# A change to a kernel

A Trainium2 kernel in Tile for eight cores. Each change is traced through the code before it is run; then its result is given, and at the end why.

## The inputs

From the reference program:

~~~python
D_MODEL = 1024
BATCH = 1
SEQ = 512
DEPTH = 1
CONV_WIDTH = 1024
CONV_K = 3
MLSTM_HEADS = 8
MLSTM_DQK = 128
MLSTM_DV = 128
MLSTM_CHUNK = 64
MLSTM_QK_W = MLSTM_HEADS * MLSTM_DQK
MLSTM_V_W = MLSTM_HEADS * MLSTM_DV
RMS_EPS = 1e-6
N_BRANCHES = 2
N_EXPERTS = 64
N_GROUPS = 8
TOPK_GROUPS = 4
GROUP_SCORE_TOPK = 2
TOP_K = 8
D_EXPERT = 256
D_SHARED = 256
ROUTED_SCALE = 2.5
PLE_DIM = 256
ALPHA = (2 * DEPTH) ** 0.25
BETA = (8 * DEPTH) ** -0.25
LN_EPS = 1e-5
IN_WIDTH = 3 * CONV_WIDTH + 2 * MLSTM_QK_W + 2 * MLSTM_V_W + 2 * MLSTM_HEADS + N_BRANCHES * D_MODEL
kernel_name = 'hybrid_conv_mlstm_moe_deepnorm'
_drawn_inputs = setup_float32
def setup_float32(seed: int = 0) -> dict:
    key = jax.random.key(0)
    ks = jax.random.split(key, 32)
    def nrm(k, shape, scale):
        return jax.random.normal(k, shape, jnp.float32) * scale
    H = MLSTM_HEADS
    return {
        'x': nrm(ks[0], (BATCH, SEQ, D_MODEL), 1.0),
        'p': nrm(ks[1], (DEPTH, BATCH, SEQ, PLE_DIM), 1.0),
        'w_in': nrm(ks[2], (DEPTH, D_MODEL, IN_WIDTH), D_MODEL ** -0.5),
        'conv_w': nrm(ks[3], (DEPTH, CONV_K, CONV_WIDTH), CONV_K ** -0.5),
        'b_igate': nrm(ks[4], (DEPTH, H), 0.1),
        'b_fgate': jnp.linspace(3.0, 6.0, H, dtype=jnp.float32)[None, :] + nrm(ks[5], (DEPTH, H), 0.1),
        'mlstm_norm_g': 1.0 + nrm(ks[6], (DEPTH, MLSTM_V_W), 0.02),
        'w_branch_a': nrm(ks[7], (DEPTH, CONV_WIDTH, D_MODEL), BETA * CONV_WIDTH ** -0.5),
        'w_branch_b': nrm(ks[8], (DEPTH, MLSTM_V_W, D_MODEL), BETA * MLSTM_V_W ** -0.5),
        'w_out': nrm(ks[9], (DEPTH, D_MODEL, D_MODEL), BETA * D_MODEL ** -0.5),
        'ln1_g': 1.0 + nrm(ks[10], (DEPTH, D_MODEL), 0.02),
        'ln1_b': nrm(ks[11], (DEPTH, D_MODEL), 0.02),
        'w_router': nrm(ks[12], (DEPTH, D_MODEL, N_EXPERTS), D_MODEL ** -0.5),
        'router_bias': nrm(ks[13], (DEPTH, N_EXPERTS), 0.01),
        'w_exp_gate': nrm(ks[14], (DEPTH, N_EXPERTS, D_MODEL, D_EXPERT), D_MODEL ** -0.5),
        'w_exp_up': nrm(ks[15], (DEPTH, N_EXPERTS, D_MODEL, D_EXPERT), D_MODEL ** -0.5),
        'w_exp_down': nrm(ks[16], (DEPTH, N_EXPERTS, D_EXPERT, D_MODEL), BETA * D_EXPERT ** -0.5),
        'w_sh_gate': nrm(ks[17], (DEPTH, D_MODEL, D_SHARED), D_MODEL ** -0.5),
        'w_sh_up': nrm(ks[18], (DEPTH, D_MODEL, D_SHARED), D_MODEL ** -0.5),
        'w_sh_down': nrm(ks[19], (DEPTH, D_SHARED, D_MODEL), BETA * D_SHARED ** -0.5),
        'w_ple_gate': nrm(ks[20], (DEPTH, D_MODEL, D_MODEL), D_MODEL ** -0.5),
        'w_ple_proj': nrm(ks[21], (DEPTH, PLE_DIM, D_MODEL), BETA * PLE_DIM ** -0.5),
        'ln2_g': 1.0 + nrm(ks[22], (DEPTH, D_MODEL), 0.02),
        'ln2_b': nrm(ks[23], (DEPTH, D_MODEL), 0.02),
    }
def setup_float32(seed=0):
    import zlib
    import numpy as np
    out = dict(_drawn_inputs(seed))
    spreads = {}
    factors = {'b_igate': 64.0, 'mlstm_norm_g': 4.488, 'ln2_g': 7.997, 'ln2_b': 8.225}
    for name, (base, spread) in spreads.items():
        noise = np.random.default_rng([zlib.crc32(name.encode()), seed]).standard_normal(out[name].shape)
        drawn = base * np.exp(spread * noise) if base else spread * noise
        out[name] = __import__('jax').numpy.asarray(drawn.astype(out[name].dtype))
    for name, factor in factors.items():
        out[name] = (out[name] * factor).astype(out[name].dtype)
    return out
def setup_inputs():
    return {k: jnp.asarray(v).astype(jnp.bfloat16) for k, v in setup_float32(0).items()}
~~~

## The kernel

This version passes the check below. Parts that the changes do not touch are left out, as marked.

~~~python
from concourse import mybir
import concourse.bass as bass
from concourse.libnrt import CoreAddress, get_dma_mask_from_physical, logical_to_physical_core_id
ACT = mybir.ActivationFunctionType
ALU = mybir.AluOpType
BF = mybir.dt.bfloat16
F32 = mybir.dt.float32
ALPHA = 2.0 ** 0.25
N_CORES = 8
CAP = 32
LIMIT = CAP
WINDOW = 4000
WOUT_TOP, BEFORE_MX, BEFORE_X1, AFTER_X1 = 7, 2, 7, 3
def input_shard_spec():
    sh = ("core_a", "core_b", "hbm")
    return {
        "conv_w": (None, None, sh),
        "b_igate": (None, sh),
        "b_fgate": (None, sh),
        "mlstm_norm_g": (None, sh),
        "w_branch_a": (None, None, sh),
        "w_branch_b": (None, None, sh),
# ... lines 23 to 31 left out
def kernel(tc, ins, outs):
    nc = tc.nc
    out = outs[0]
    G = [list(range(N_CORES))]
    pid = nc.sync.partition_id()
    vpid = nc.vector.partition_id()
    def sync_dep(later, earlier, why):
        tc.add_manual_dep(
            later.ins,
            earlier.ins.name,
            mybir.DependencyInfo(mybir.DependencyClass.Sync, mybir.DependencyReason.DATA),
            reason=why,
        )
    with tc.sbuf_pool(name="sb", bufs=1) as sb, tc.psum_pool(name="ps", bufs=8) as psp, tc.manual_schedule():
        def ps(shape, dt=F32, name="ps"):
            return psp.tile(shape, dt, name=name, tag="ps")
        pools = {"cur": sb}
        def P(shape, dt, name, tag=None):
            return sb.tile(shape, dt, name=name, tag=tag or name)
        mixctx = tc.sbuf_pool(name="mix", bufs=1)
        pools["cur"] = mixctx.__enter__()
        def T(shape, dt, name, tag=None, bufs=None):
            kw = {"bufs": bufs} if bufs else {}
            return pools["cur"].tile(shape, dt, name=name, tag=tag or name, **kw)
# ... lines 56 to 62 left out
        Q, K, O, CI, CO, CV, M0, M1, V = range(9)
        col = {CI: 0, CO: 1024, CV: 2048, Q: 3072, K: 4096, V: 5120, O: 6144, M0: 7184, M1: 8208}
        def load_win(b):
            nc.sync.dma_start(
                out=wvg[:, :, 0:128] if b == V else win[:, b],
                in_=ins["w_in"][0, :, bass.ds(pid * 128 + col[b], 128)].rearrange("(k p) c -> p k c", p=128),
            )
# ... lines 70 to 90 left out
        lnp = {}
        def load_ln(nm):
            lnp[nm] = P([128, 512], BF, nm)
            for f in range(2):
                load(lnp[nm][64 * f:64 * f + 64, :], ins[nm][0, 512 * f:512 * f + 512].partition_broadcast(64))
        chain = []
        behind, pending = [], []
        window = [WINDOW]
        def load(out, in_, ns=120):
            d = nc.sync.dma_start(out=out, in_=in_)
            if pending:
                sync_dep(d, pending.pop(), "leave the queue to the exchange")
            total = ns
            for before, ns_before in reversed(chain):
                if total + ns_before > window[0]:
                    sync_dep(d, before, "keep few loads in flight")
                    break
                total += ns_before
            chain.append((d, ns))
# ... lines 110 to 113 left out
        wout = P([128, 8, 1024], BF, "wout", tag="big16")
        def load_wout(qs):
            for q in qs:
                load(wout[:, q], ins["w_out"][0, 128 * q:128 * q + 128], 790)
# ... lines 118 to 132 left out
        wpg = P([128, 8, 128], BF, "wpg")
        wsgu = P([128, 2, 8, 32], BF, "wsgu")
# ... lines 135 to 139 left out
        for e in range(8):
            for dst, src in ((wg, "w_exp_gate"), (wu, "w_exp_up"), (wd, "w_exp_down")):
                for h in range(2):
                    if dst is wd:
                        todo.append((wd[:, e, h], ins[src][0, e, 128 * h:128 * h + 128]))
                    else:
                        todo.append((dst[:, e, 4 * h:4 * h + 4], ins[src][0, e].rearrange("(p k) c -> p k c", k=8)[:, 4 * h:4 * h + 4]))
        def load_experts(n):
            for _ in range(min(n, len(todo))):
                d, src = todo.pop(0)
                load(d, src, 790)
        marks = P([1, 8], F32, "marks")
        def mark(after=None):
            behind.append(after or nc.gpsimd.memset(marks[:, len(behind) % 8:len(behind) % 8 + 1], 0.0))
            pending.append(behind[-1])
        ident = P([128, 128], BF, "ident")
        identf = P([128, 128], F32, "identf")
# ... lines 157 to 165 left out
        warm_in = P([128, 512], BF, "warm_in")
# ... lines 167 to 186 left out
        nc.vector.scalar_tensor_tensor(out=alphaI[:, 1, :], in0=identf[:], scalar=ALPHA, in1=alphaI[:, 0, :], op0=ALU.mult, op1=ALU.subtract)
        def warm(n, cols=512):
            p = ps([128, 512], name="warm")
            for _ in range(n):
                nc.tensor.matmul(out=p[:, 0:cols], lhsT=ident[:], rhs=warm_in[:, 0:cols], start=True, stop=True)
        warm(5)
        def bcast(dst, src, stream=0, **kw):
            with tc.collective(replica_groups=G, shared_outs=[dst], sems=1, stream=stream) as cc:
                inc = cc.remote_dma_broadcast_einops(dst, src, remote_sem=cc.sems[0], **kw)
                cc.wait_inc(cc.sems[0], inc, acquire=[dst])
        xT = T([128, 8, 512], BF, "xT", tag="b8b")
        bgf = T([128, 2], F32, "bgf")
# ... lines 199 to 236 left out
        po = ps([128, 4, 128])
        def zo(i):
            for k in range(8):
                nc.tensor.matmul(out=po[:, i, :], lhsT=xT[:, k, 128 * i:128 * i + 128], rhs=win[:, O, k, :], start=(k == 0), stop=(k == 7))
# ... lines 241 to 257 left out
        nc.scalar.copy(ogt[:], po[:])
        def zT(b):
            p = ps([128, 512])
            for k in range(8):
                nc.tensor.matmul(out=p[:], lhsT=win[:, b, k, :], rhs=xT[:, k, :], start=(k == 0), stop=(k == 7))
            return p
# ... lines 264 to 267 left out
        D = []
# ... lines 269 to 287 left out
        pco = ps([128, 512])
        def part(p, b, ks):
            for k in ks:
                nc.tensor.matmul(out=p[:], lhsT=win[:, b, k, :], rhs=xT[:, k, :], start=(k == 0), stop=(k == 7))
        part(pco, CO, range(0, 4))
        W = []
        for i in range(4):
            pS = ps([128, 512 - 128 * i])
            nc.tensor.matmul(out=pS[:], lhsT=kT[:, 128 * i:128 * i + 128], rhs=qT[:, 128 * i:512], start=True, stop=True)
            Wi = T([128, 512 - 128 * i], BF, f"W{i}")
            nc.vector.tensor_tensor(out=Wi[:], in0=pS[:], in1=D[i][:], op=ALU.mult)
            W.append(Wi)
        pMt = ps([128, 4])
        for i in range(4):
            nc.tensor.matmul(out=pMt[:, i:i + 1], lhsT=Mr[:, 128 * i:128 * i + 128], rhs=onesf[0:1, 0:1], start=True, stop=True)
        enm = T([128, 4], F32, "enm")
        nc.vector.tensor_tensor(out=enm[:], in0=pMt[:], in1=Fc[:], op=ALU.add)
        nc.scalar.activation(enm[:], enm[:], ACT.Exp, scale=-1.0)
        part(pco, CO, range(4, 8))
        nc.gpsimd.tensor_scalar(out=ogt[:], in0=ogt[:], scalar1=1.0, scalar2=None, op0=ALU.add)
        nc.gpsimd.tensor_tensor(out=ogt[:], in0=ogt[:], in1=ng2[:].unsqueeze(1).to_broadcast([128, 4, 128]), op=ALU.mult)
        pnd = [ps([128, 2, 129]), ps([128, 2, 129])]
# ... lines 310 to 316 left out
        gt1 = T([128, 512], BF, "gt1")
        inc = ccb.remote_dma_broadcast_einops(yaA[:], yaT[:], remote_sem=ccb.sems[0], repeat="R (p k) f -> S (R p) k f", sizes={"k": 8})
        ccb.wait_inc(ccb.sems[0], inc, acquire=[yaA[:]])
        mark()
        load_wout(range(WOUT_TOP, 8))
# ... lines 322 to 329 left out
        for j in range(4):
            nc.scalar.activation(junk[:], pnd[j // 2][:, j % 2, 0:128], ACT.Square, scale=128.0 ** -0.5, accum_out=ssq[:, j:j + 1])
        nc.vector.tensor_tensor(out=den[:], in0=den[:], in1=enm[:], op=ALU.max)
        nc.vector.scalar_tensor_tensor(out=t2[:], in0=den[:], scalar=1e-6, in1=den[:], op0=ALU.mult, op1=ALU.mult)
        nc.vector.tensor_tensor(out=t2[:], in0=t2[:], in1=ssq[:], op=ALU.add)
        sc = T([128, 4], F32, "sc")
        nc.gpsimd.tensor_tensor(out=sc[:], in0=t2[:], in1=half_m[:].to_broadcast([128, 4]), op=ALU.pow)
        nc.scalar.activation(gt1[:], pm1[:], ACT.Tanh, scale=0.5)
        pm0 = ps([128, 512])
        part(pm0, M0, range(0, 5))
        yb = T([128, 4, 128], BF, "yb")
        pyT = ps([128, 4, 128], BF)
        for h in range(2):
            nc.vector.tensor_tensor(out=ogt[:, 2 * h:2 * h + 2, :], in0=pnd[h][:, :, 0:128], in1=ogt[:, 2 * h:2 * h + 2, :], op=ALU.mult)
        for j in range(4):
            nc.vector.tensor_scalar(out=yb[:, j, :], in0=ogt[:, j, :], scalar1=sc[:, j:j + 1], scalar2=None, op0=ALU.mult)
            nc.tensor.transpose(out=pyT[:, j, :], in_=yb[:, j, :], identity=ident[:])
        nc.vector.tensor_copy(ybT[:].rearrange("p (j c) -> p j c", j=4), pyT[:])
        part(pm0, M0, range(5, 8))
        nc.scalar.activation(gt0[:], pm0[:], ACT.Tanh, scale=0.5)
        nc.scalar.preload_act_table_set("silu_and_others")
        pA = ps([128, 512])
        for k in range(8):
            nc.tensor.matmul(out=pA[:], lhsT=wa[:, k, :], rhs=yaA[:, k, :], start=(k == 0), stop=(k == 7))
        inc = ccb.remote_dma_broadcast_einops(ybA, ybT[:], remote_sem=ccb.sems[1], repeat="R (p k) f -> S (R p) k f", sizes={"k": 8})
        ccb.wait_inc(ccb.sems[1], inc, acquire=[ybA])
        cxb.__exit__(None, None, None)
        mxA = T([128, 8, 64], BF, "mxA")
        x1A = P([128, 8, 1024], BF, "x1big", tag="big16b")[:, 0:4, :]
        gA = P([128, 4, 8], BF, "gA")
        cx = tc.collective(replica_groups=G, shared_outs=[mxA[:], x1A, gA[:]], sems=3, stream=1)
        cc = cx.__enter__()
        mark()
        load(wpg[:], ins["w_ple_gate"][0].rearrange("(p k) c -> p k c", k=8), 760)
        load(wsgu[:, 0], ins["w_sh_gate"][0].rearrange("(p k) c -> p k c", k=8), 180)
        load(wsgu[:, 1], ins["w_sh_up"][0].rearrange("(p k) c -> p k c", k=8), 180)
        load_experts(BEFORE_MX)
        for g in (gt0, gt1):
            nc.gpsimd.tensor_scalar(out=g[:], in0=g[:], scalar1=0.5, scalar2=0.5, op0=ALU.mult, op1=ALU.add)
        rbf = P([64, 64], F32, "rbf")
        nc.gpsimd.tensor_copy(rbf[:], rbb[:])
        mxa = T([128, 512], F32, "mxa", tag="f0")
        nc.vector.tensor_tensor(out=mxa[:], in0=gt0[:], in1=pA[:], op=ALU.mult)
        pgb = ps([128, 2, 4, 128], BF)
        for n, nm in enumerate(("ln1_g", "ln1_b")):
            for c in range(4):
                nc.tensor.transpose(out=pgb[:, n, c, :], in_=lnp[nm][:].rearrange("q (p c) -> q c p", c=4)[:, c, :], identity=ident[:])
        gbT = T([128, 2, 4, 2, 64], BF, "gbT", tag="gbT")
        nc.scalar.copy(gbT[:].rearrange("p n c f q -> p (n c f q)"), pgb[:].rearrange("p n c q -> p (n c q)"))
        wrg = P([128, 8, 64], F32, "wrg")
        for f in range(2):
            nc.vector.tensor_tensor(
                out=wrg[:, 4 * f:4 * f + 4, :], in0=wrb[:, 4 * f:4 * f + 4, :],
                in1=gbT[:, 0, :, f, :], op=ALU.mult)
        ph = [ps([128, 256]), ps([128, 256])]
        for h in range(2):
            for f in range(2):
                for n in range(2):
                    nc.tensor.matmul(out=ph[h][64 * f:64 * f + 64, :], lhsT=alphaI[:, n, 64 * f:64 * f + 64], rhs=xres[:, 256 * h:256 * h + 256], start=(n == 0), stop=False)
        mxb = T([128, 512], F32, "mxb", tag="f1")
        mx = T([128, 512], BF, "mx", tag="kT")
# ... lines 391 to 394 left out
        for h in range(2):
            hs = slice(256 * h, 256 * h + 256)
            nc.vector.tensor_tensor(out=mxb[:, hs], in0=gt1[:, hs], in1=pB[h][:], op=ALU.mult)
            last = nc.vector.tensor_tensor(out=mx[:, hs], in0=mxa[:, hs], in1=mxb[:, hs], op=ALU.add)
        inc = cc.remote_dma_broadcast_einops(mxA[:], mx[:], remote_sem=cc.sems[0], rearrange="R q (S a) -> S q R a")
        cc.wait_inc(cc.sems[0], inc, acquire=[mxA[:]])
        mark(last)
        load_experts(BEFORE_X1)
        pT = P([128, 2, 4, 128], BF, "pT")
        ppt = ps([128, 2, 4, 128], BF)
        for kk in range(2):
            for t in range(4):
                nc.tensor.transpose(out=ppt[:, kk, t, :], in_=psb[:, t, 128 * kk:128 * kk + 128], identity=ident[:])
        nc.scalar.copy(pT[:], ppt[:])
        psum_gb = ps([64, 2, 64])
        for n in range(2):
            for f in range(2):
                for c in range(4):
                    nc.tensor.matmul(out=psum_gb[:, n, :], lhsT=gbT[:, n, c, f, :], rhs=wrb[:, 4 * f + c, :], start=(f == 0 and c == 0), stop=(f == 1 and c == 3))
        gbw = P([64, 2, 64], F32, "gbw")
        nc.vector.tensor_scalar(out=gbw[:, 0, :], in0=psum_gb[:, 0, :], scalar1=-1.0, scalar2=None, op0=ALU.mult)
        nc.vector.tensor_copy(gbw[:, 1, :], psum_gb[:, 1, :])
        for h in range(2):
            for k in range(8):
                for f in range(2):
                    lo = 512 * f + 256 * h
                    nc.tensor.matmul(out=ph[h][64 * f:64 * f + 64, :], lhsT=mxA[:, k, :], rhs=wout[:, k, lo:lo + 256], start=False, stop=(k == 7))
        mixctx.__exit__(None, None, None)
        moectx = tc.sbuf_pool(name="moe", bufs=1, reuse_waits="tile")
        pools["cur"] = moectx.__enter__()
        def norm_stats(pin, tagp):
            pmm = ps([128, 2], name="pmm")
            nc.tensor.matmul(out=pmm[:], lhsT=onesf[0:1, :], rhs=eps[:], start=True, stop=False)
            st = T([128, len(pin), 6], F32, tagp + "st")
            for n in range(len(pin)):
                nc.vector.bn_stats(out=st[:, n, :], in_=pin[n])
            mv = T([128, 2], F32, tagp + "mv")
            nc.vector.bn_aggr(out=mv[:], in_=st[:])
            nc.vector.scalar_tensor_tensor(out=mv[:, 1:2], in0=mv[:, 0:1], scalar=mv[:, 0:1], in1=mv[:, 1:2], op0=ALU.mult, op1=ALU.add)
            nc.tensor.matmul(out=pmm[:], lhsT=pair[:], rhs=mv[:], start=False, stop=True)
            mm = T([128, 2], F32, tagp + "mm")
            nc.vector.tensor_copy(mm[:], pmm[:])
            va_ = T([128, 1], F32, tagp + "va")
            nc.vector.scalar_tensor_tensor(out=va_[:], in0=mm[:, 0:1], scalar=mm[:, 0:1], in1=mm[:, 1:2], op0=ALU.mult, op1=ALU.subtract, reverse1=True)
            rs = T([128, 1], F32, tagp + "rs")
            nc.gpsimd.tensor_tensor(out=rs[:], in0=va_[:], in1=half_m[:], op=ALU.pow)
            return mm, rs
        def norm_half(h, c, out, pin, pieces, mm, rs, g, b):
            for n, (c0, w) in enumerate(pieces):
                if c0 // 256 == h:
                    hs = slice(c0, c0 + w)
                    nc.vector.scalar_tensor_tensor(out=c[:, hs], in0=pin[n], scalar=mm[:, 0:1], in1=g[:, hs], op0=ALU.subtract, op1=ALU.mult)
            hs = slice(256 * h, 256 * h + 256)
            nc.vector.scalar_tensor_tensor(out=out[:, hs], in0=c[:, hs], scalar=rs[:], in1=b[:, hs], op0=ALU.mult, op1=ALU.add)
        r1 = T([128, 512], F32, "r1")
        pxt = ps([128, 4, 128])
        xrT = T([128, 4, 128], F32, "xrT")
        pin1 = [ph[0][:], ph[1][:]]
        mm1, rs1 = norm_stats(pin1, "n1")
        ppj = ps([128, 4, 128])
        for t in range(4):
            for kk in range(2):
                nc.tensor.matmul(out=ppj[:, t, :], lhsT=pT[:, kk, t, :], rhs=wpp[:, kk, :], start=(kk == 0), stop=(kk == 1))
        for h in range(2):
            nc.scalar.copy(r1[:, 256 * h:256 * h + 256], ph[h][:])
        for c in range(4):
            nc.tensor.transpose(out=pxt[:, c, :], in_=r1[:].rearrange("q (p c) -> q c p", c=4)[:, c, :], identity=identf[:])
        nc.scalar.copy(xrT[:], pxt[:])
        ppr = P([128, 4, 128], F32, "ppr")
        nc.scalar.mul(ppr[:], ppj[:], 0.5)
        warm(3)
        plg = ps([64, 64])
        for c in range(4):
            for f in range(2):
                nc.tensor.matmul(out=plg[:], lhsT=xrT[:, c, 64 * f:64 * f + 64], rhs=wrg[:, 4 * f + c, :], start=(c == 0 and f == 0), stop=(c == 3 and f == 1))
        c1 = T([128, 512], F32, "n1c")
        x1 = T([128, 512], F32, "x1")
        x1b = T([128, 512], BF, "x1b")
        inc = 0
        for h in range(2):
            hs = slice(256 * h, 256 * h + 256)
            norm_half(h, c1, x1b, pin1, ((0, 256), (256, 256)), mm1, rs1, lnp["ln1_g"], lnp["ln1_b"])
            for f in range(2):
                lo = 512 * f + 256 * h
                inc += cc.remote_dma_broadcast_einops(
                    x1A[:, :, lo:lo + 256], x1b[64 * f:64 * f + 64, hs], remote_sem=cc.sems[1],
                    repeat="R (p t) f -> S (R p) t f", sizes={"t": 4})
        cc.wait_inc(cc.sems[1], inc, acquire=[x1A])
        mark()
        load_experts(AFTER_X1)
        lg = T([64, 64], F32, "lg")
        nc.vector.scalar_tensor_tensor(out=lg[:], in0=gbw[:, 0, :], scalar=mm1[0:64, 0:1], in1=plg[:], op0=ALU.mult, op1=ALU.add)
        nc.vector.scalar_tensor_tensor(out=lg[:], in0=lg[:], scalar=rs1[0:64, :], in1=gbw[:, 1, :], op0=ALU.mult, op1=ALU.add)
        sco = T([64, 64], F32, "sco")
        nc.scalar.activation(sco[:], lg[:], ACT.Tanh, scale=0.5)
        nc.vector.tensor_scalar(out=sco[:], in0=sco[:], scalar1=0.5, scalar2=0.5, op0=ALU.mult, op1=ALU.add)
        sel = T([64, 64], F32, "sel")
        nc.vector.tensor_tensor(out=sel[:], in0=sco[:], in1=rbf[:], op=ALU.add)
        srt = T([64, 8, 8], F32, "srt")
        for g in range(8):
            nc.vector.max(out=srt[:, g, :], in_=sel[:, 8 * g:8 * g + 8])
        gsc = T([64, 8], F32, "gsc")
        nc.vector.tensor_tensor(out=gsc[:], in0=srt[:, :, 0], in1=srt[:, :, 1], op=ALU.add)
        gso = T([64, 8], F32, "gso")
        nc.vector.max(out=gso[:], in_=gsc[:])
        gpen = T([64, 8], F32, "gpen")
        nc.vector.tensor_scalar(out=gpen[:], in0=gsc[:], scalar1=gso[:, 3:4], scalar2=-1.0e30, op0=ALU.is_lt, op1=ALU.mult)
        selm = T([64, 8, 8], F32, "selm")
        nc.vector.tensor_tensor(out=selm[:], in0=sel[:].rearrange("p (g e) -> p g e", g=8), in1=gpen[:].unsqueeze(2).to_broadcast([64, 8, 8]), op=ALU.add)
        top = T([64, 8], F32, "top")
        nc.vector.max(out=top[:], in_=selm[:].rearrange("p g e -> p (g e)"))
        wsel = T([64, 64], F32, "wsel")
        nc.vector.scalar_tensor_tensor(out=wsel[:], in0=selm[:].rearrange("p g e -> p (g e)"), scalar=top[:, 7:8], in1=sco[:], op0=ALU.is_ge, op1=ALU.mult)
        wsum = T([64, 1], F32, "wsum")
        last = nc.vector.reduce_sum(out=wsum[:], in_=wsel[:], axis=mybir.AxisListType.X)
        wrec = T([64, 1], F32, "wrec")
        nc.vector.reciprocal(wrec[:], wsum[:])
        gat = T([64, 64], BF, "gat")
        nc.vector.tensor_scalar(out=gat[:], in0=wsel[:], scalar1=wrec[:], scalar2=2.5, op0=ALU.mult, op1=ALU.mult)
        inc = cc.remote_dma_broadcast_einops(gA[:], gat[:], remote_sem=cc.sems[2], rearrange="R (p t) (S e) -> S (R p) t e", sizes={"t": 4})
        cc.wait_inc(cc.sems[2], inc, acquire=[gA[:]])
        mark(last)
        load_experts(6)
        load(wsd[0:32, :], ins["w_sh_down"][0])
        load_experts(2)
        load_ln("ln2_g")
        load_experts(2)
        load_ln("ln2_b")
        load_experts(48)
        cx.__exit__(None, None, None)
        warm(9)
        x1T = T([128, 8, 4, 128], BF, "x1T", tag="c8")
        for t in range(4):
            pt = ps([128, 8, 128], BF)
            for k in range(8):
                nc.tensor.transpose(out=pt[:, k, :], in_=x1A[:, t, :].rearrange("p (d k) -> p k d", k=8)[:, k, :], identity=ident[:])
            nc.vector.tensor_copy(x1T[:, 0:5, t, :], pt[:, 0:5])
            nc.scalar.copy(x1T[:, 5:8, t, :], pt[:, 5:8])
        ppg = ps([128, 4, 128])
        def ple_gate(ts):
            for t in ts:
                for k in range(8):
                    nc.tensor.matmul(out=ppg[:, t, :], lhsT=x1T[:, k, t, :], rhs=wpg[:, k, :], start=(k == 0), stop=(k == 7))
        ple_gate((0, 1))
        msk = T([128, 4, 8], BF, "msk")
        nc.vector.tensor_scalar(out=msk[:], in0=gA[:], scalar1=0.0, scalar2=None, op0=ALU.is_gt)
        ppos = ps([128, 64])
        nc.tensor.matmul(out=ppos[:, 0:32], lhsT=tris[:], rhs=msk[:].rearrange("p t e -> p (t e)"), start=True, stop=True)
        nc.tensor.matmul(out=ppos[0:1, 32:64], lhsT=ones_b[:], rhs=msk[:].rearrange("p t e -> p (t e)"), start=True, stop=True)
        ple_gate((2, 3))
        GT = T([128, 9, 128], BF, "GT")
        pos = T([128, 32], F32, "pos")
        nc.vector.scalar_tensor_tensor(out=pos[:], in0=ppos[:, 0:32], scalar=1.0, in1=msk[:].rearrange("p t e -> p (t e)"), op0=ALU.add, op1=ALU.mult)
        count = T([1, 32], F32, "count")
        nc.scalar.copy(count[:], ppos[0:1, 32:64])
        S = T([128, 32, CAP], BF, "S")
        SW = T([128, 32, CAP], BF, "SW")
        for t in range(4):
            sl = slice(8 * t, 8 * t + 8)
            nc.vector.tensor_tensor(
                out=S[:, sl, :], in0=iota[:].unsqueeze(1).to_broadcast([128, 8, CAP]),
                in1=pos[:, sl].unsqueeze(2).to_broadcast([128, 8, CAP]), op=ALU.is_equal)
            nc.gpsimd.tensor_tensor(
                out=SW[:, sl, :], in0=S[:, sl, :],
                in1=gA[:, t, :].unsqueeze(2).to_broadcast([128, 8, CAP]), op=ALU.mult)
        xe = P([128, 8, 4, 256], BF, "xe", tag="big16")
        n_ev = 0
        for tp in range(2):
            for k in range(8):
                pg = ps([128, 2, 256])
                for tt in range(2):
                    t = 2 * tp + tt
                    nc.tensor.matmul(out=pg[:, tt, :], lhsT=x1A[:, t, :].rearrange("p (d k) -> p k d", k=8)[:, k, :], rhs=S[:, 8 * t:8 * t + 8, :].rearrange("p e c -> p (e c)"), start=True, stop=True)
                eng = nc.vector.tensor_copy if n_ev % 2 == 1 and n_ev != 15 else nc.scalar.copy
                n_ev += 1
                eng(xe[:, k, 2 * tp:2 * tp + 2, :], pg[:])
        plt = T([128, 4, 128], F32, "plt")
        nc.scalar.activation(plt[:], ppg[:], ACT.Tanh, scale=0.5)
        psh = ps([128, 2, 128])
        for gu in range(2):
            for k in range(8):
                for t in range(4):
                    nc.tensor.matmul(out=psh[32 * t:32 * t + 32, gu, :], lhsT=wsgu[:, gu, k, :], rhs=x1T[:, k, t, :], start=(k == 0), stop=(k == 7))
        shs = T([128, 128], F32, "shs")
        nc.scalar.activation(shs[:], psh[:, 0, :], ACT.Silu)
        nc.vector.tensor_tensor(out=GT[:, 8, :], in0=shs[:], in1=psh[:, 1, :], op=ALU.mult)
        nc.vector.scalar_tensor_tensor(out=x1[:], in0=c1[:], scalar=rs1[:], in1=lnp["ln1_b"][:], op0=ALU.mult, op1=ALU.add)
        ple = T([128, 4, 128], BF, "ple")
        nc.vector.scalar_tensor_tensor(out=ple[:], in0=plt[:], scalar=1.0, in1=ppr[:], op0=ALU.add, op1=ALU.mult)
        pleA = T([64, 8, 128], BF, "pleA")
        bcast(pleA[:], ple[:], rearrange="R (S p) t c -> S (p t) R c", sizes={"t": 4})
        oe = P([128, 8, 1024], BF, "oe", tag="big16b")
        r2 = T([128, 512], F32, "r2")
        def gate_up(e):
            pgu = ps([128, 2, 2, 4, CAP])
            for gu, w in ((0, wg), (1, wu)):
                for f in range(2):
                    for k in range(8):
                        nc.tensor.matmul(out=pgu[:, gu, f], lhsT=w[:, e, k, 128 * f:128 * f + 128], rhs=xe[:, k, :, CAP * e:CAP * e + CAP], start=(k == 0), stop=(k == 7))
            sg = T([128, 2, 128], BF, "sg", bufs=2)
            nc.scalar.activation(sg[:], pgu[:, 0].rearrange("p f t c -> p f (t c)"), ACT.Silu)
            hT = T([128, 2, 128], BF, "hT", bufs=2)
            nc.vector.tensor_tensor(out=hT[:], in0=sg[:], in1=pgu[:, 1].rearrange("p f t c -> p f (t c)"), op=ALU.mult)
            return hT
        def down(e, hT):
            for hf in range(2):
                pd = ps([128, 512])
                for f in range(2):
                    nc.tensor.matmul(out=pd[:], lhsT=hT[:, f, :], rhs=wd[:, e, f, 512 * hf:512 * hf + 512], start=(f == 0), stop=(f == 1))
                eng = nc.vector.tensor_copy if hf == 0 else nc.scalar.copy
                eng(oe[:, e, 512 * hf:512 * hf + 512], pd[:])
        def crowded():
            yy = P([128, 4, 1024], F32, "yy", tag="big16")
            gres = T([128, 4, 8], F32, "gres")
            g2 = T([128, 4, 8], F32, "g2")
            diag = [T([128, 2, 4, 128], BF, f"diag{n}", tag=tag) for n, tag in enumerate(("xrT", "plt"))]
            sgx = T([128, 512], BF, "sgx", tag="x1b")
            hx = T([128, 4, 2, 128], BF, "hx", tag="r1")
            banks = [ps([128, 512], name="crowd") for _ in range(4)]
            with tc.If(n_over > 0):
                nc.vector.scalar_tensor_tensor(out=gres[:], in0=pos[:].rearrange("p (t e) -> p t e", t=4), scalar=LIMIT + 0.5, in1=gA[:], op0=ALU.is_gt, op1=ALU.mult)
                for t in range(4):
                    for j in range(4):
                        nc.sync.dma_start(out=g2[32 * t:32 * t + 32, j, :], in_=gres[32 * j:32 * j + 32, t, :])
                for n in range(2):
                    nc.vector.memset(diag[n][:], 0.0)
                    for t in range(4):
                        ts = slice(32 * t, 32 * t + 32)
                        nc.vector.tensor_copy(diag[n][ts, :, :, ts], GT[ts, 0:4, 64 * n:64 * n + 64].rearrange("p e (j c) -> p j e c", j=2))
                for j in range(4):
                    for hf in range(2):
                        pc = banks[(2 * j + hf) % 4]
                        for e in range(4):
                            nc.tensor.matmul(out=pc[:], lhsT=diag[j // 2][:, j % 2, e, :], rhs=oe[:, e, 512 * hf:512 * hf + 512], start=(e == 0), stop=(e == 3))
                        eng = nc.vector.tensor_copy if hf == 0 else nc.scalar.copy
                        eng(yy[:, j, 512 * hf:512 * hf + 512], pc[:])
                with tc.For_i(0, n_over) as i:
                    e = nc.values_load(which[:, bass.ds(i, 1)], min_val=0, max_val=7)
                    for f in range(2):
                        pgx, pux = banks[2 * f:2 * f + 2]
                        for w, pp in ((wg, pgx), (wu, pux)):
                            for k in range(8):
                                nc.tensor.matmul(out=pp[:], lhsT=w[:, bass.ds(e, 1), k, 128 * f:128 * f + 128].squeeze(1), rhs=x1T[:, k].rearrange("p t c -> p (t c)"), start=(k == 0), stop=(k == 7))
                        nc.scalar.activation(sgx[:], pgx[:], ACT.Silu)
                        nc.vector.tensor_tensor(out=hx[:, :, f].rearrange("p j (t c) -> p t j c", t=4), in0=sgx[:].rearrange("p (t j c) -> p t j c", t=4, j=4), in1=pux[:].rearrange("p (t j c) -> p t j c", t=4, j=4), op=ALU.mult)
                    for j in range(4):
                        for hf in range(2):
                            pd = banks[(2 * j + hf) % 4]
                            for f in range(2):
                                nc.tensor.matmul(out=pd[:], lhsT=hx[:, j, f], rhs=wd[:, bass.ds(e, 1), f, 512 * hf:512 * hf + 512].squeeze(1), start=(f == 0), stop=(f == 1))
                            ys = yy[:, j, 512 * hf:512 * hf + 512]
                            nc.vector.scalar_tensor_tensor(out=ys, in0=pd[:], scalar=g2[:, j, bass.ds(e, 1)], in1=ys, op0=ALU.mult, op1=ALU.add)
                nc.vector.tensor_copy(oe[:, 0:4, :], yy[:])
                nc.vector.memset(GT[:, 0:4, :], 0.0)
                for t in range(4):
                    ts = slice(32 * t, 32 * t + 32)
                    for j in range(4):
                        nc.vector.tensor_copy(GT[ts, j, 32 * j:32 * j + 32], ident[ts, ts])
        for t in range(1, 4):
            nc.gpsimd.tensor_copy(wsd[32 * t:32 * t + 32, :], wsd[0:32, :])
        prev = gate_up(0)
        for e in range(1, 8):
            cur = gate_up(e)
            if e == 7:
                crowded()
            down(e - 1, prev)
            prev = cur
            if e == 1:
                pGT = ps([128, 8, 128], BF)
                for ee in range(8):
                    for t in range(4):
                        nc.tensor.transpose(out=pGT[32 * t:32 * t + 32, ee, :], in_=SW[:, 8 * t + ee, :], identity=ident[:], tile_position=(0, 32 * t))
                nc.vector.tensor_copy(GT[:, 0:8, :], pGT[:])
            if e == 2:
                ppl = ps([128, 512])
                for f in range(2):
                    nc.tensor.matmul(out=ppl[64 * f:64 * f + 64, :], lhsT=ident[0:64, 0:64], rhs=pleA[:, 4 * f:4 * f + 4, :].rearrange("p r c -> p (r c)"), start=True, stop=True, tile_position=(0, 64 * f))
                nc.vector.scalar_tensor_tensor(out=r2[:], in0=x1[:], scalar=ALPHA, in1=ppl[:], op0=ALU.mult, op1=ALU.add)
            if e == 3:
                full = T([1, 8], F32, "full")
                nc.vector.tensor_reduce(out=full[:], in_=count[:].rearrange("p (t e) -> p e t", t=4), axis=mybir.AxisListType.X, op=ALU.max)
                over = T([1, 9], F32, "over")
                nc.vector.tensor_scalar(out=over[:, 0:8], in0=full[:], scalar1=LIMIT + 0.5, scalar2=None, op0=ALU.is_gt)
                nc.vector.reduce_sum(out=over[:, 8:9], in_=over[:, 0:8], axis=mybir.AxisListType.X)
                nc.vector.scalar_tensor_tensor(out=full[:], in0=full[:], scalar=8.0, in1=iota8[:], op0=ALU.mult, op1=ALU.add)
                nc.vector.max(out=over[:, 0:8], in_=full[:])
                which = T([1, 16], mybir.dt.int32, "which")
                nc.vector.tensor_copy(which[:, 0:9], over[:])
                nc.vector.tensor_scalar(out=which[:, 0:8], in0=which[:, 0:8], scalar1=7, scalar2=None, op0=ALU.bitwise_and)
            if e == 5:
                n_over = nc.values_load(which[:, 8:9], min_val=0, max_val=8)
        down(7, prev)
        yr = T([128, 8, 512], BF, "yr", tag="d8")
        fin = T([128, 8, 512], BF, "fin", tag="c8")
        pieces = ((0, 128), (128, 128), (256, 128), (384, 128))
        cx = tc.collective(replica_groups=G, shared_outs=[yr[:], fin[:]], sems=6)
        cc = cx.__enter__()
        for n, (c0, w) in enumerate(pieces):
            py = [ps([128, 2, w], name=f"py{n}{t}") for t in range(4)]
            def cols(a):
                return a.rearrange("p (h f) -> p h f", h=2)[:, :, c0:c0 + w]
            for e in range(9):
                for t in range(4):
                    ts = slice(32 * t, 32 * t + 32)
                    nc.tensor.matmul(out=py[t][:], lhsT=GT[ts, (e + 8) % 9, :], rhs=cols(wsd[ts, :] if e == 0 else oe[ts, e - 1, :]), start=(e == 0), stop=(e == 8), tile_position=(32 * t, 0))
            yp = T([128, 4, 2, w], BF, f"yp{n}")
            for t in range(4):
                eng = nc.vector.tensor_copy if t % 2 == 0 else nc.scalar.copy
                eng(yp[:, t], py[t][:])
            inc = 0
            for hf in range(2):
                inc += cc.remote_dma_broadcast_einops(yr[64 * hf:64 * hf + 64, :, c0:c0 + w], yp[:, :, hf, :], remote_sem=cc.sems[n], rearrange="R (S p) t f -> S (p t) R f", sizes={"t": 4})
            cc.wait_inc(cc.sems[n], inc, acquire=[yr[:, :, c0:c0 + w]])
        pr = []
        for n, (c0, w) in enumerate(pieces):
            pr.append(ps([128, w], name="pr"))
            for hf in range(2):
                hs = slice(64 * hf, 64 * hf + 64)
                nc.tensor.matmul(out=pr[n][hs, :], lhsT=identf[hs, hs], rhs=r2[hs, c0:c0 + w], start=True, stop=False, tile_position=(64 * hf, 64 * hf))
        for n, (c0, w) in enumerate(pieces):
            for R in range(8):
                for hf in range(2):
                    hs = slice(64 * hf, 64 * hf + 64)
                    nc.tensor.matmul(out=pr[n][hs, :], lhsT=ident[hs, hs], rhs=yr[hs, R, c0:c0 + w], start=False, stop=(R == 7), tile_position=(64 * hf, 64 * hf))
        pin2 = [p[:] for p in pr]
        mm2, rs2 = norm_stats(pin2, "n2")
        c2 = T([128, 512], F32, "n2c")
        o2 = T([128, 512], BF, "o2")
        for h in range(2):
            norm_half(h, c2, o2, pin2, pieces, mm2, rs2, lnp["ln2_g"], lnp["ln2_b"])
        for arm in tc.SwitchCoreId([mybir.EngineType.Pool]):
            rank = arm.logical % 8
# ... lines 727 to 733 left out
            if rank == 0:
                total = sum(get_dma_mask_from_physical(c, chip[0]).bit_count() for c in chip)
                for h in range(2):
                    cc.wait_inc(cc.sems[4 + h], total, acquire=[fin[:, :, 256 * h:256 * h + 256]])
        cx.__exit__(None, None, None)
        for h in range(2):
# ... lines 740 to 747 left out
~~~

## The check

Each version is built for the chip and then run in the instruction-level simulator with its race detector on. The run must end, and the outputs must be finite and agree with the reference within bounds. A version can fail by a data race, a semaphore race, a deadlock, NaN or inf, wrong values, a read of memory that it has not written, or a refusal by the build. The simulator fills memory that was never written with NaN and refuses most reads of bytes that still belong to an earlier tile. Tile gives a tile its slot at its first write; tiles of one tag take their slots in the order in which the code first writes them, while other ready work may be reordered; a deadlock over slots is found when the kernel is built. The race detector takes semaphore waits and drains, with what follows from them, as order. Queue order serves between TensorE's matmuls and transposes, except in the row-tile case below; on another engine it does not order a compute instruction's write after an earlier compute instruction's read, whatever the distance. It also counts as data races, when nothing orders them, two engines on one PSUM bank and 32-partition quadrant, reads included; two matmuls from different row tiles of one tiling mode into one bank and quadrant; and two Pool instructions in which different Q7 cores both read or both write the same 16 partitions, the cores being counted from each operand's start partition. A wait on an engine's compute instruction covers its earlier compute instructions. Most reads of SBUF or PSUM bytes last written under another tensor's name are refused, padding included.

## Change 1, to the kernel above

~~~diff
--- before.py
+++ after.py
@@ -357,7 +357,7 @@
         mxA = T([128, 8, 64], BF, "mxA")
         x1A = P([128, 8, 1024], BF, "x1big", tag="big16b")[:, 0:4, :]
         gA = P([128, 4, 8], BF, "gA")
-        cx = tc.collective(replica_groups=G, shared_outs=[mxA[:], x1A, gA[:]], sems=3, stream=1)
+        cx = tc.collective(replica_groups=G, shared_outs=[mxA[:], x1A, gA[:]], sems=4, stream=1)
         cc = cx.__enter__()
         mark()
         load(wpg[:], ins["w_ple_gate"][0].rearrange("(p k) c -> p k c", k=8), 760)
@@ -451,18 +451,17 @@
         xrT = T([128, 4, 128], F32, "xrT")
         pin1 = [ph[0][:], ph[1][:]]
         mm1, rs1 = norm_stats(pin1, "n1")
+        for h in range(2):
+            nc.scalar.copy(r1[:, 256 * h:256 * h + 256], ph[h][:])
+        for c in range(4):
+            nc.tensor.transpose(out=pxt[:, c, :], in_=r1[:].rearrange("q (p c) -> q c p", c=4)[:, c, :], identity=identf[:])
         ppj = ps([128, 4, 128])
         for t in range(4):
             for kk in range(2):
                 nc.tensor.matmul(out=ppj[:, t, :], lhsT=pT[:, kk, t, :], rhs=wpp[:, kk, :], start=(kk == 0), stop=(kk == 1))
-        for h in range(2):
-            nc.scalar.copy(r1[:, 256 * h:256 * h + 256], ph[h][:])
-        for c in range(4):
-            nc.tensor.transpose(out=pxt[:, c, :], in_=r1[:].rearrange("q (p c) -> q c p", c=4)[:, c, :], identity=identf[:])
         nc.scalar.copy(xrT[:], pxt[:])
         ppr = P([128, 4, 128], F32, "ppr")
         nc.scalar.mul(ppr[:], ppj[:], 0.5)
-        warm(3)
         plg = ps([64, 64])
         for c in range(4):
             for f in range(2):
@@ -470,16 +469,23 @@
         c1 = T([128, 512], F32, "n1c")
         x1 = T([128, 512], F32, "x1")
         x1b = T([128, 512], BF, "x1b")
-        inc = 0
+        def by_k(a):
+            return a.rearrange("q (p k) -> q k p", k=8)
         for h in range(2):
             hs = slice(256 * h, 256 * h + 256)
-            norm_half(h, c1, x1b, pin1, ((0, 256), (256, 256)), mm1, rs1, lnp["ln1_g"], lnp["ln1_b"])
+            nc.vector.scalar_tensor_tensor(out=c1[:, hs], in0=ph[h][:], scalar=mm1[:, 0:1], in1=lnp["ln1_g"][:, hs], op0=ALU.subtract, op1=ALU.mult)
+        for h in range(2):
+            hs = slice(256 * h, 256 * h + 256)
+            nc.vector.scalar_tensor_tensor(
+                out=x1b[:, hs].rearrange("q (k p) -> q k p", k=4), in0=by_k(c1[:])[:, 4 * h:4 * h + 4, :], scalar=rs1[:],
+                in1=by_k(lnp["ln1_b"][:])[:, 4 * h:4 * h + 4, :], op0=ALU.mult, op1=ALU.add)
+            inc = 0
             for f in range(2):
                 lo = 512 * f + 256 * h
                 inc += cc.remote_dma_broadcast_einops(
-                    x1A[:, :, lo:lo + 256], x1b[64 * f:64 * f + 64, hs], remote_sem=cc.sems[1],
+                    x1A[:, :, lo:lo + 256], x1b[64 * f:64 * f + 64, hs], remote_sem=cc.sems[(1, 3)[h]],
                     repeat="R (p t) f -> S (R p) t f", sizes={"t": 4})
-        cc.wait_inc(cc.sems[1], inc, acquire=[x1A])
+            cc.wait_inc(cc.sems[(1, 3)[h]], inc, acquire=[x1A[:, :, 512 * f + 256 * h:512 * f + 256 * h + 256] for f in range(2)])
         mark()
         load_experts(AFTER_X1)
         lg = T([64, 64], F32, "lg")
@@ -522,26 +528,41 @@
         load_ln("ln2_b")
         load_experts(48)
         cx.__exit__(None, None, None)
-        warm(9)
+        warm(4)
+        def x1k(t, k):
+            return x1A[:, t, :].rearrange("p (f k d) -> p k f d", f=2, k=8)[:, k]
         x1T = T([128, 8, 4, 128], BF, "x1T", tag="c8")
-        for t in range(4):
-            pt = ps([128, 8, 128], BF)
-            for k in range(8):
-                nc.tensor.transpose(out=pt[:, k, :], in_=x1A[:, t, :].rearrange("p (d k) -> p k d", k=8)[:, k, :], identity=ident[:])
-            nc.vector.tensor_copy(x1T[:, 0:5, t, :], pt[:, 0:5])
-            nc.scalar.copy(x1T[:, 5:8, t, :], pt[:, 5:8])
+        for h in range(2):
+            for tp in range(2):
+                pt = ps([128, 2, 4, 128], BF)
+                for tt in range(2):
+                    t = 2 * tp + tt
+                    for k in range(4):
+                        nc.tensor.transpose(out=pt[:, tt, k, :], in_=x1k(t, 4 * h + k), identity=ident[:])
+                    eng = nc.vector.tensor_copy if h == 1 and tp == 1 else nc.scalar.copy
+                    eng(x1T[:, 4 * h:4 * h + 4, t, :], pt[:, tt])
+            if h == 0:
+                warm(1)
         ppg = ps([128, 4, 128])
-        def ple_gate(ts):
+        psh = ps([128, 2, 128])
+        def ple_gate(h, ts):
             for t in ts:
-                for k in range(8):
+                for k in range(4 * h, 4 * h + 4):
                     nc.tensor.matmul(out=ppg[:, t, :], lhsT=x1T[:, k, t, :], rhs=wpg[:, k, :], start=(k == 0), stop=(k == 7))
-        ple_gate((0, 1))
+        def shared(h):
+            for gu in range(2):
+                for k in range(4 * h, 4 * h + 4):
+                    for t in range(4):
+                        nc.tensor.matmul(out=psh[32 * t:32 * t + 32, gu, :], lhsT=wsgu[:, gu, k, :], rhs=x1T[:, k, t, :], start=(k == 0), stop=(k == 7))
+        ple_gate(0, range(4))
+        ple_gate(1, (0, 1))
+        shared(0)
         msk = T([128, 4, 8], BF, "msk")
         nc.vector.tensor_scalar(out=msk[:], in0=gA[:], scalar1=0.0, scalar2=None, op0=ALU.is_gt)
         ppos = ps([128, 64])
         nc.tensor.matmul(out=ppos[:, 0:32], lhsT=tris[:], rhs=msk[:].rearrange("p t e -> p (t e)"), start=True, stop=True)
         nc.tensor.matmul(out=ppos[0:1, 32:64], lhsT=ones_b[:], rhs=msk[:].rearrange("p t e -> p (t e)"), start=True, stop=True)
-        ple_gate((2, 3))
+        ple_gate(1, (2, 3))
         GT = T([128, 9, 128], BF, "GT")
         pos = T([128, 32], F32, "pos")
         nc.vector.scalar_tensor_tensor(out=pos[:], in0=ppos[:, 0:32], scalar=1.0, in1=msk[:].rearrange("p t e -> p (t e)"), op0=ALU.add, op1=ALU.mult)
@@ -557,6 +578,8 @@
             nc.gpsimd.tensor_tensor(
                 out=SW[:, sl, :], in0=S[:, sl, :],
                 in1=gA[:, t, :].unsqueeze(2).to_broadcast([128, 8, CAP]), op=ALU.mult)
+        plt = T([128, 4, 128], F32, "plt")
+        nc.scalar.activation(plt[:], ppg[:], ACT.Tanh, scale=0.5)
         xe = P([128, 8, 4, 256], BF, "xe", tag="big16")
         n_ev = 0
         for tp in range(2):
@@ -564,17 +587,15 @@
                 pg = ps([128, 2, 256])
                 for tt in range(2):
                     t = 2 * tp + tt
-                    nc.tensor.matmul(out=pg[:, tt, :], lhsT=x1A[:, t, :].rearrange("p (d k) -> p k d", k=8)[:, k, :], rhs=S[:, 8 * t:8 * t + 8, :].rearrange("p e c -> p (e c)"), start=True, stop=True)
+                    nc.tensor.matmul(out=pg[:, tt, :], lhsT=x1k(t, k), rhs=S[:, 8 * t:8 * t + 8, :].rearrange("p e c -> p (e c)"), start=True, stop=True)
                 eng = nc.vector.tensor_copy if n_ev % 2 == 1 and n_ev != 15 else nc.scalar.copy
                 n_ev += 1
                 eng(xe[:, k, 2 * tp:2 * tp + 2, :], pg[:])
-        plt = T([128, 4, 128], F32, "plt")
-        nc.scalar.activation(plt[:], ppg[:], ACT.Tanh, scale=0.5)
-        psh = ps([128, 2, 128])
-        for gu in range(2):
-            for k in range(8):
-                for t in range(4):
-                    nc.tensor.matmul(out=psh[32 * t:32 * t + 32, gu, :], lhsT=wsgu[:, gu, k, :], rhs=x1T[:, k, t, :], start=(k == 0), stop=(k == 7))
+        shared(1)
+        pGT = ps([128, 8, 128], BF)
+        for ee in range(8):
+            for t in range(4):
+                nc.tensor.transpose(out=pGT[32 * t:32 * t + 32, ee, :], in_=SW[:, 8 * t + ee, :], identity=ident[:], tile_position=(0, 32 * t))
         shs = T([128, 128], F32, "shs")
         nc.scalar.activation(shs[:], psh[:, 0, :], ACT.Silu)
         nc.vector.tensor_tensor(out=GT[:, 8, :], in0=shs[:], in1=psh[:, 1, :], op=ALU.mult)
@@ -660,10 +681,6 @@
             down(e - 1, prev)
             prev = cur
             if e == 1:
-                pGT = ps([128, 8, 128], BF)
-                for ee in range(8):
-                    for t in range(4):
-                        nc.tensor.transpose(out=pGT[32 * t:32 * t + 32, ee, :], in_=SW[:, 8 * t + ee, :], identity=ident[:], tile_position=(0, 32 * t))
                 nc.vector.tensor_copy(GT[:, 0:8, :], pGT[:])
             if e == 2:
                 ppl = ps([128, 512])
~~~

### Trace

1. Hunks in order.
   - Collective: `sems=3` becomes `sems=4`.
   - r1 copies and `pxt` transposes move ahead of `ppj`; `warm(3)` goes.
   - LN1 apply: c1 for both halves first, then x1b written k-major within each half; sends use `cc.sems[1]` and `cc.sems[3]`, with one wait per half.
   - `warm(9)` becomes `warm(4)`. New view `x1k`. x1T is built from four `pt` banks ordered by (h, tp), with `warm(1)` between.
   - `ple_gate(h, ts)` and `shared(h)` split the k range in two; `psh` is allocated earlier.
   - `plt` activation moves before the gather; the gather uses `x1k`.
   - `shared(1)` and the `pGT` transposes move after the gather; the e == 1 arm keeps only the copy.

2. Semaphores. The gates still use `cc.sems[2]`; halves use indices 1 and 3, below 4. `inc = 0` now stands inside the h loop, so each wait gets only its own two sends (f = 0, 1). Could one half's arrivals satisfy the other's wait? No, the semaphores differ. The acquire lists cover columns 0–255 and 512–767 for h = 0, and 256–511 and 768–1023 for h = 1: together all of x1A. The loop `for f in range(2)` inside the list has its own scope. Closed.

3. r1 and `ppj`. `pxt` is written from r1 after both copies; the producers precede in code and Tile adds the cross-engine waits. VectorE's bn_stats and ScalarE's copy both read `ph`; these reads existed before, and Tile serializes same-bank accesses by two engines. `ppj` reads pT and wpp only. No new name is unread or unwritten here.

4. LN1 layout. `by_k` maps [q, 512] as (p 64, k 8), so feature 8p + k within the f half goes to (k, p). The h = 0 write takes k 0..3 over all 64 p, so it reads columns from both halves of c1. Is c1 complete? The first loop writes c1 for h = 0 and h = 1 before the second loop starts. Output x1b[:, 0:256] is (k 4, p 64): 256 elements, as on the input side. All operands are in SBUF, both tensor inputs start at partition 0, scalar `rs1` is [128, 1]. Legal.

5. x1A indices. A sent column is 512f + 256h + 64k' + p, with k = 4h + k', which is 512f + 64k + p. `x1k` reads `(f k d)` with f = 2, k = 8: column 512f + 64k + d. First case k = 0: columns 0–63 and 512–575; k = 5: 320–383 and 832–895; k = 7: 448–511 and 960–1023. Free index 64f + d stands for feature 512f + 8d + k = 8(64f + d) + k, what the old `(d k)` view gave. The `(p k)` weight loads still match. The later x1 recomputation uses c1 and ln1_b in natural order. Values agree.

6. x1T. `pt` is [128, 2, 4, 128] BF: 2 × 4 × 128 × 2 = 2048 bytes, one bank. For h = 0, tp = 0 the slots tt = 0, 1 receive k 0..3 of t 0 and 1, then ScalarE copies each to x1T[:, 0:4, t]. For h = 1, tp = 1 VectorE copies both. Only one engine evacuates a given `pt`. All 32 (k, t) slots get written before any matmul reads them. Transposes do not accumulate, so flags cleared inside `pt` cost nothing.

7. `ppg` is [128, 4, 128] F32: 2048 bytes, exactly one bank holding four groups. Before, each t ran k 0..7 to the end before the next t started. Now `ple_gate(0, range(4))` runs, per t, k = 0..3 with `start=(k == 0)`.
   - t = 0: k = 0 has start; columns 0–127 are overwritten and their bits set; k = 1..3 add.
   - t = 1: k = 0 has start. By the Trainium skill's PSUM page, a first matmul clears the written bits of the whole 2 KiB bank over the quadrants it writes, here all four. Bits of columns 0–127 are cleared while their data stays.
   - t = 2 and t = 3 likewise; after t = 3 only columns 384–511 have their bits set.

   Then `ple_gate(1, (0, 1))`: t = 0, k = 4 has `start=False`, so at a clear bit it overwrites. The partial sum over k = 0..3 is lost; k = 5..7 add. t = 1 goes the same way, and `ple_gate(1, (2, 3))` does it to t = 2. Only t = 3 keeps all eight terms.

8. Does anything restore the bits or data in between? `shared(0)` writes `psh`, another live tile in another bank. `ppos` is another tile too. No memset to 0 with flags off is present, and a write by another engine would not set bits. So three of four token tiles have a gate made of four of eight contraction terms.

9. `psh` is [128, 2, 128] F32, 1024 bytes, one bank. `shared(0)`: gu = 0, k 0..3 for quadrants t = 0..3, with start at k = 0 in each quadrant; the quadrants are independent. Then gu = 1, k = 0, per t, has start in the same bank and quadrant, clearing the gu = 0 bits. `shared(1)`: gu = 0, k = 4 overwrites, so the Silu input loses half its terms. gu = 1 keeps its bits and is complete. The same fault again.

10. Remaining places. PSUM slots: across the gather `psh` is held, `ppg` is freed by `plt`, `ppos` by pos and count, and `pg` rotates. `pGT` then stays live until e == 1, alongside `pgu` for e = 0 and 1 and the `pd` pair: well within 8. No removed consumer holds a slot, so no cycle appears.

11. `pGT` in its new place reads SW, written by Pool per t earlier in the code; 8 × 128 × 2 = 2048 bytes, column positions 32t, with K at 128, so no two row tiles meet. The copy to GT[:, 0:8] at e == 1 stays, apart from GT[:, 8]. crowded runs at e == 7, still after this.

12. Size of the error. `plt` is a tanh of half the dot product for t = 0..2; the gate multiplies `ppr`, enters r2, and LN2 with ln2_g near 8 scales it to the output. The weights are drawn with D_MODEL^-0.5, so the dropped half carries about half the variance of the gate's input. The Silu loss adds to it. Everything is finite, as overwritten sums are ordinary numbers.

13. Weighing. Layout, semaphores, slots and reads all close. The lost partial sums in `ppg` (t = 0, 1, 2) and in `psh` (gu = 0) follow from queue order on one engine, so they occur on every schedule and raise no error. Forecast: the run should end with finite outputs that differ from the reference.

Verdict before the run: it gives wrong values (chance of passing: 4 in 100).

### Result

The version was refused by the build.

~~~text
AssertionError: matmul: the stationary operand (lhsT) lowers to [[8192, 128], [512, 2], [1, 64]], which must be a [K, M] pattern with exactly one free dimension (got 3 dims including the partition dim); slice or rearrange lhsT so its free dims merge (the compiler back end: "RHS AP can only have one free dimension")
~~~

## Trying a fix

The build refuses a stationary operand [[8192, 128], [512, 2], [1, 64]]. Row 8192 is that of x1big, so the line is `x1k`: for fixed k, d steps 1 over 64 columns and f steps 512. They merge only when 64 times the d step equals the f step. The change's k-major columns broke this; the old (d k) view had step 8. A repair that keeps one `x1k` operand per (t, k) needs one step per k; this one also keeps contiguous sends per half. Column 512h + 256f + 4d + k' gives both, as 64 × 4 = 256; the x1b order, send offsets, acquire and `x1k` must agree. Moving only `x1k` would misplace features. Steps 7 and 9 hold as a hidden second fault: later starts in `ppg` and `psh` clear open groups' bits, so only the first matmul per bank and quadrant may start.

~~~diff
--- before.py
+++ after.py
@@ -478,13 +478,13 @@
             hs = slice(256 * h, 256 * h + 256)
             nc.vector.scalar_tensor_tensor(
-                out=x1b[:, hs].rearrange("q (k p) -> q k p", k=4), in0=by_k(c1[:])[:, 4 * h:4 * h + 4, :], scalar=rs1[:],
+                out=x1b[:, hs].rearrange("q (p k) -> q k p", k=4), in0=by_k(c1[:])[:, 4 * h:4 * h + 4, :], scalar=rs1[:],
                 in1=by_k(lnp["ln1_b"][:])[:, 4 * h:4 * h + 4, :], op0=ALU.mult, op1=ALU.add)
             inc = 0
             for f in range(2):
-                lo = 512 * f + 256 * h
+                lo = 512 * h + 256 * f
                 inc += cc.remote_dma_broadcast_einops(
                     x1A[:, :, lo:lo + 256], x1b[64 * f:64 * f + 64, hs], remote_sem=cc.sems[(1, 3)[h]],
                     repeat="R (p t) f -> S (R p) t f", sizes={"t": 4})
-            cc.wait_inc(cc.sems[(1, 3)[h]], inc, acquire=[x1A[:, :, 512 * f + 256 * h:512 * f + 256 * h + 256] for f in range(2)])
+            cc.wait_inc(cc.sems[(1, 3)[h]], inc, acquire=[x1A[:, :, 512 * h:512 * h + 512]])
         mark()
         load_experts(AFTER_X1)
@@ -531,5 +531,5 @@
         warm(4)
         def x1k(t, k):
-            return x1A[:, t, :].rearrange("p (f k d) -> p k f d", f=2, k=8)[:, k]
+            return x1A[:, t, :].rearrange("p (h g k) -> p h k g", h=2, k=4)[:, k // 4, k % 4]
         x1T = T([128, 8, 4, 128], BF, "x1T", tag="c8")
         for h in range(2):
@@ -549,10 +549,10 @@
             for t in ts:
                 for k in range(4 * h, 4 * h + 4):
-                    nc.tensor.matmul(out=ppg[:, t, :], lhsT=x1T[:, k, t, :], rhs=wpg[:, k, :], start=(k == 0), stop=(k == 7))
+                    nc.tensor.matmul(out=ppg[:, t, :], lhsT=x1T[:, k, t, :], rhs=wpg[:, k, :], start=(k == 0 and t == 0), stop=(k == 7))
         def shared(h):
             for gu in range(2):
                 for k in range(4 * h, 4 * h + 4):
                     for t in range(4):
-                        nc.tensor.matmul(out=psh[32 * t:32 * t + 32, gu, :], lhsT=wsgu[:, gu, k, :], rhs=x1T[:, k, t, :], start=(k == 0), stop=(k == 7))
+                        nc.tensor.matmul(out=psh[32 * t:32 * t + 32, gu, :], lhsT=wsgu[:, gu, k, :], rhs=x1T[:, k, t, :], start=(k == 0 and gu == 0), stop=(k == 7))
         ple_gate(0, range(4))
         ple_gate(1, (0, 1))
~~~

Each `x1k` slice becomes 128 elements at step 4, and index g = 64f + d still stands for feature 8g + k, so the weights match. Sends stay 256 columns wide and each half's acquire covers 512 columns. In `ppg` one start clears the bank, and the other column groups overwrite at clear bits and then add; `psh` does so per quadrant. The remaining risk is an order or slot fault elsewhere in the change that the refusal hid; it weighs lightly. Chance of passing: 85 in 100.

The patched version stopped with an error in the simulator.

~~~text
concourse.bass_interp.WorkerFailure: Worker process crashed during simulation: 2 (exit code 1), 3 (exit code 1), 4 (exit code 1), 5 (exit code 1), 6 (exit code 1), 8 (exit code 1)
Worker 2 raised RuntimeError: I-904: start=False matmul into ps_882 outside an open accumulation group in that PSUM bank (none started, already stopped, or the data belongs to another group): missing start=True?
(The other workers' errors are in this exception's `raised`, and on stderr.)
~~~

### A second try, on top of the first

The run shows that the refused operand is cured: the version built, and another fault that it hid now shows. The message refuses a start=False matmul into ps_882 outside an open accumulation group in its bank. The first patch fell short here: with one start per bank it left `stop=(k == 7)` on every column group. In `ppg`, t = 1 already begins with start=False beside the group of t = 0, and t = 0, k = 7 stops before t = 1, k = 4 arrives; `psh` has the same pattern over gu in each quadrant. Which of them ps_882 is, the message leaves open. A repair has to give every sum kept open across halves its own start and stop. Four `ppg` banks and two `psh` banks do that and keep the split; moving only the stops would leave sums begun without a start.

~~~diff
--- before.py
+++ after.py
@@ -544,15 +544,15 @@
             if h == 0:
                 warm(1)
-        ppg = ps([128, 4, 128])
-        psh = ps([128, 2, 128])
+        ppg = [ps([128, 128]) for _ in range(4)]
+        psh = [ps([128, 128]) for _ in range(2)]
         def ple_gate(h, ts):
             for t in ts:
                 for k in range(4 * h, 4 * h + 4):
-                    nc.tensor.matmul(out=ppg[:, t, :], lhsT=x1T[:, k, t, :], rhs=wpg[:, k, :], start=(k == 0 and t == 0), stop=(k == 7))
+                    nc.tensor.matmul(out=ppg[t][:], lhsT=x1T[:, k, t, :], rhs=wpg[:, k, :], start=(k == 0), stop=(k == 7))
         def shared(h):
             for gu in range(2):
                 for k in range(4 * h, 4 * h + 4):
                     for t in range(4):
-                        nc.tensor.matmul(out=psh[32 * t:32 * t + 32, gu, :], lhsT=wsgu[:, gu, k, :], rhs=x1T[:, k, t, :], start=(k == 0 and gu == 0), stop=(k == 7))
+                        nc.tensor.matmul(out=psh[gu][32 * t:32 * t + 32, :], lhsT=wsgu[:, gu, k, :], rhs=x1T[:, k, t, :], start=(k == 0), stop=(k == 7))
         ple_gate(0, range(4))
         ple_gate(1, (0, 1))
@@ -580,5 +580,6 @@
                 in1=gA[:, t, :].unsqueeze(2).to_broadcast([128, 8, CAP]), op=ALU.mult)
         plt = T([128, 4, 128], F32, "plt")
-        nc.scalar.activation(plt[:], ppg[:], ACT.Tanh, scale=0.5)
+        for t in range(4):
+            nc.scalar.activation(plt[:, t, :], ppg[t][:], ACT.Tanh, scale=0.5)
         xe = P([128, 8, 4, 256], BF, "xe", tag="big16")
         n_ev = 0
@@ -598,6 +599,6 @@
                 nc.tensor.transpose(out=pGT[32 * t:32 * t + 32, ee, :], in_=SW[:, 8 * t + ee, :], identity=ident[:], tile_position=(0, 32 * t))
         shs = T([128, 128], F32, "shs")
-        nc.scalar.activation(shs[:], psh[:, 0, :], ACT.Silu)
-        nc.vector.tensor_tensor(out=GT[:, 8, :], in0=shs[:], in1=psh[:, 1, :], op=ALU.mult)
+        nc.scalar.activation(shs[:], psh[0][:], ACT.Silu)
+        nc.vector.tensor_tensor(out=GT[:, 8, :], in0=shs[:], in1=psh[1][:], op=ALU.mult)
         nc.vector.scalar_tensor_tensor(out=x1[:], in0=c1[:], scalar=rs1[:], in1=lnp["ln1_b"][:], op0=ALU.mult, op1=ALU.add)
         ple = T([128, 4, 128], BF, "ple")
~~~

Each `ppg` sum has a bank to itself, and a `psh` bank holds one group per quadrant, so no start clears another open sum and no stop closes one early. The new risk is bank space: four `ppg`, two `psh` and `ppos` make seven of eight. The four `plt` reads precede the gather, which frees four banks for `pg`, and `pGT` follows. An unseen fault elsewhere in the change weighs more than the slots. Chance of passing: 86 in 100.

The patched version passed the check.

The run confirms that the build and the simulator accept both mends together; the patched version was not run on a chip. It cures both faults. It gives up bank sharing: six banks replace two, and one `plt` activation becomes four. "Moving only the stops would leave sums begun without a start" was not tested. "A repair has to give every sum kept open across halves its own start and stop" is stricter than the PSUM rule, by which the first patch's one start per bank and quadrant gives the right sums on a chip. A whole-tile start in each shared bank, as in `pmm`, with the stop left to the bank's last matmul, might also satisfy the checker.

## Why change 1 failed

The rule on the stationary operand comes from the message. Before the change, the `(d k)` view kept it, with step 8 and count 128. The message does not show whether the gather or a transpose was refused; both take `x1k`.

The second fault has its rule on the PSUM page of the Trainium skill: a start clears the bits of its whole bank over the quadrants it writes, so an unfinished neighbour's next matmul overwrites. Before the change each sum in a quadrant ran its eight k without another's start between.

The first patch met a rule of the checker: a `start=False` matmul such as these needs an open group in its bank. On the chip, by the same page, a last-matmul flag changes nothing, and a first write at clear bits overwrites, so one start per bank and quadrant would have served there.

On a chip. The build refuses this version, so no program exists and nothing reaches a chip.

The trace in hindsight. Step 5 has the indices right but stopped short. It wrote that `x1k` covers "columns 0–63 and 512–575" for k = 0 and closed with "Values agree". It never asked whether a two-run view may be a stationary operand. The gap, beside `lhsT=x1k(t, k)`, was the visible sign. Step 4 tested legality only for the LN1 operands, and step 13's "Layout ... close" repeats the omission.

Steps 7 and 9 hold by the PSUM page. The build refused before their fault could run, and no run showed the wrong values. The patched version has no such overlap: each `ppg` sum has its own bank, and each `psh` bank has one sum per quadrant. The words "Forecast: the run should end" ranked a run-time fault without clearing the build. Step 13's "raise no error" fits a chip but was not established for the simulator: the later I-904 shows that it checks a `start=False` matmul against the open group of its bank, so the same overlap might have stopped the run before any outputs were compared.

To carry over. When a change re-lays a tile so that a view feeding `lhsT` alters, write out that view's step and count pairs and check that its free dimensions merge into one, besides checking that the elements agree. When it splits a sum in time, check every start and stop in the same bank and quadrant between the halves.
